# A change to a kernel

A Trainium2 kernel in raw Bass. Each change is traced through the code before it is run; then its result is given, and at the end why.

## The inputs

From the reference program:

~~~python
D_MODEL = 1024
BATCH = 1
SEQ = 256
DEPTH = 1
D_PLE = 256
D_ATTN = D_MODEL // 2
HEAD_DIM = 64
N_ATTN_HEADS = D_ATTN // HEAD_DIM
D_POOL = D_MODEL - D_ATTN
POOL_WINDOWS = (2, 4, 8, 16)
N_POOL_GROUPS = len(POOL_WINDOWS)
POOL_GROUP_DIM = D_POOL // N_POOL_GROUPS
D_MIX = D_ATTN + D_POOL
D_IN_PROJ = 3 * D_ATTN + D_POOL
MOBA_BLOCK = 256
MOBA_TOPK = 3
Q_CHUNK = 64
REL_BUCKETS = 32
REL_MAX_DIST = 128
N_EXPERT_GROUPS = 4
EXPERTS_PER_GROUP = 8
D_EXPERT = 512
TOP_K_INNER = 2
RMS_EPS = 1e-6
kernel_name = "hymba_moba_pool_hiermoe_block"
_drawn_inputs = setup_inputs
def setup_inputs(seed: int = 0) -> dict:
    key = jax.random.key(seed)
    ks = jax.random.split(key, 24)
    f32 = jnp.float32
    nrm = lambda k, shape, s: jax.random.normal(k, shape, f32) * s
    L, G, E = DEPTH, N_EXPERT_GROUPS, EXPERTS_PER_GROUP
    return {
        "x": nrm(ks[0], (BATCH, SEQ, D_MODEL), 1.0),
        "p": nrm(ks[1], (DEPTH, BATCH, SEQ, D_PLE), 1.0),
        "g_mix": 1.0 + nrm(ks[2], (L, D_MODEL), 0.05),
        "w_in": nrm(ks[3], (L, D_MODEL, D_IN_PROJ), D_MODEL ** -0.5),
        "w_pool": nrm(ks[4], (L, N_POOL_GROUPS, POOL_GROUP_DIM, POOL_GROUP_DIM), POOL_GROUP_DIM ** -0.5),
        "pool_scale": 1.0 + nrm(ks[5], (L, D_POOL), 0.1),
        "w_out": nrm(ks[6], (L, D_MIX, D_MODEL), D_MIX ** -0.5),
        "rel_bias": nrm(ks[7], (REL_BUCKETS, N_ATTN_HEADS), 0.5),
        "g_ffn": 1.0 + nrm(ks[8], (L, D_MODEL), 0.05),
        "w_r1": nrm(ks[9], (L, D_MODEL, G), D_MODEL ** -0.5),
        "b_r1": nrm(ks[10], (L, G), 0.01),
        "w_r2": nrm(ks[11], (L, G, D_MODEL, E), D_MODEL ** -0.5),
        "b_r2": nrm(ks[12], (L, G, E), 0.01),
        "w_gate": nrm(ks[13], (L, G, E, D_MODEL, D_EXPERT), D_MODEL ** -0.5),
        "w_up": nrm(ks[14], (L, G, E, D_MODEL, D_EXPERT), D_MODEL ** -0.5),
        "w_down": nrm(ks[15], (L, G, E, D_EXPERT, D_MODEL), D_EXPERT ** -0.5),
        "g_ple": 1.0 + nrm(ks[16], (L, D_MODEL), 0.05),
        "w_ple_proj": nrm(ks[17], (L, D_PLE, D_MODEL), D_PLE ** -0.5),
        "w_ple_gate": nrm(ks[18], (L, D_MODEL, D_MODEL), D_MODEL ** -0.5),
        "g_final": 1.0 + nrm(ks[19], (D_MODEL,), 0.05),
    }
def setup_inputs(seed=0):
    import zlib
    import numpy as np
    out = dict(_drawn_inputs(seed))
    spreads = {}
    factors = {'b_r1': 8.0, 'b_r2': 3.13, 'g_ple': 7.163}
    for name, (base, spread) in spreads.items():
        noise = np.random.default_rng([zlib.crc32(name.encode()), seed]).standard_normal(out[name].shape)
        drawn = base * np.exp(spread * noise) if base else spread * noise
        out[name] = __import__('jax').numpy.asarray(drawn.astype(out[name].dtype))
    for name, factor in factors.items():
        out[name] = (out[name] * factor).astype(out[name].dtype)
    return out
~~~

## The kernel

This version passes the check below. Parts that the changes do not touch are left out, as marked.

~~~python
from contextlib import ExitStack
import numpy as np
import concourse.bass as bass
from concourse import mybir
F32 = mybir.dt.float32
I32 = mybir.dt.int32
ALU = mybir.AluOpType
ACT = mybir.ActivationFunctionType
AX = mybir.AxisListType.X
P = 128
SEQ = 256
TILES = SEQ // P
D = 1024
HEADS, HEAD_DIM = 8, 64
D_ATTN = HEADS * HEAD_DIM
GROUPS, GROUP_EXPERTS, D_EXPERT = 4, 8, 512
EXPERTS = GROUPS * GROUP_EXPERTS
QUAD = 4
SLOTS = 32
QUADS_PER_STEP = 2
STEPS = EXPERTS // QUAD // QUADS_PER_STEP
PASSES = SEQ // SLOTS
D_PLE = 256
POOL_WINDOWS = (2, 4, 8, 16)
POOL_GROUPS = len(POOL_WINDOWS)
PAD = 16
BUCKETS, MAX_DIST = 32, 128
EPS = 1e-6
MASKED = -1e30
RING = 8
UNIT = 4096
W_IN_UNITS, W_OUT_UNITS, QUAD_UNITS = 4, 2, 12
EARLY = (2, 3, 4)
FIRST_EXPERT_UNIT = W_IN_UNITS + W_OUT_UNITS - len(EARLY)
STEP_UNITS = QUADS_PER_STEP * QUAD_UNITS
STEP_USES = STEP_UNITS // RING
EXPERT_UNITS = STEPS * STEP_UNITS
BIAS_ROW = 384
NO_SLOT = 1000.0
PLE_BANKS = ((4, 5), (6, 4))
C_IDENT, C_FLIP, C_EARLIER, C_ONES, C_SLOT, C_FIRST, C_EDGE = 0, 128, 256, 384, 512, 544, 576
C_KEPT = C_EDGE + POOL_GROUPS * PAD
def layer_kernel(nc, a, out):
    with ExitStack() as ctx:
        def sbuf(name, cols, dt=F32, rows=P):
            return ctx.enter_context(nc.sbuf_tensor(name, [rows, cols], dt))
        def sem(name):
            return ctx.enter_context(nc.semaphore(name))
        ring = ctx.enter_context(nc.sbuf_tensor("ring", [P, RING, UNIT], F32))
        x_sb = ctx.enter_context(nc.sbuf_tensor("x_sb", [P, TILES, D], F32))
        h_sb = ctx.enter_context(nc.sbuf_tensor("h_sb", [P, TILES, D], F32))
        hT = ctx.enter_context(nc.sbuf_tensor("hT", [P, 8, SEQ], F32))
# ... lines 53 to 57 left out
        gains = ctx.enter_context(nc.sbuf_tensor("gains", [P, 3, 8], F32))
        g_final = sbuf("g_final_sb", D)
        consts = sbuf("consts", C_KEPT)
        w_pool = ctx.enter_context(nc.sbuf_tensor("w_pool_sb", [P, POOL_GROUPS, P], F32))
        pool_scale = sbuf("pool_scale_sb", POOL_GROUPS)
        router = ctx.enter_context(nc.sbuf_tensor("router", [P, 8, GROUPS + EXPERTS], F32))
# ... lines 64 to 67 left out
        sum_sq = sbuf("sum_sq", 16)
        base = sbuf("base", 8)
        root = sbuf("root", 8)
        rstd = sbuf("rstd", 8)
        row_max = ctx.enter_context(nc.sbuf_tensor("row_max", [P, HEADS, TILES], F32))
        neg_max = ctx.enter_context(nc.sbuf_tensor("neg_max", [P, HEADS, TILES], F32))
        row_sum = ctx.enter_context(nc.sbuf_tensor("row_sum", [P, TILES, HEADS], F32))
        row_inv = ctx.enter_context(nc.sbuf_tensor("row_inv", [P, TILES, HEADS], F32))
        routing = sbuf("routing", 12 * TILES * EXPERTS)
        tiny = ctx.enter_context(nc.sbuf_tensor("tiny", [P, 16, TILES], F32))
        ranks = ctx.enter_context(nc.sbuf_tensor("ranks", [P, TILES, EXPERTS], F32))
# ... lines 79 to 82 left out
        earlier = consts[:, C_EARLIER:C_EARLIER + P]
# ... lines 84 to 101 left out
        ple = [v_area[:, :], hT[:, 0:4, :].rearrange("p c t -> p (c t)")]
# ... lines 103 to 123 left out
        scratch = attn_area[:, 0:1024]
        pT = attn_area[:, 1536:2048].rearrange("p (c t) -> p c t", c=2)
        p_sb = h_sb[:, 0, 512:1024].rearrange("p (t n) -> p t n", t=TILES)
        gateT = bias_area[:, :].rearrange("p (c t) -> p c t", c=8)
        mixT = hT
        psum = ctx.enter_context(nc.psum_tensor("psum", [P, 8, 512], F32))
        bias_dram = nc.dram_tensor("bias_by_distance", [HEADS, BIAS_ROW], F32, kind="Internal").ap()
# ... lines 131 to 140 left out
        squared, squared_vec, based, rooted, inverted, normed = map(
            sem, ("squared", "squared_vec", "based", "rooted", "inverted", "normed"))
# ... lines 143 to 151 left out
            sem, ("scores_ps", "scored", "exped", "probs_ps", "probs_sb"))
        attn_ps, attn_sb, attnT_ps, attnT_sb, mix_ps = map(
            sem, ("attn_ps", "attn_sb", "attnT_ps", "attnT_sb", "mix_ps"))
        logitsT_ps, logitsT_sb, logits_ps, exp_in, exp_out, chosen, rank_ps, routed = map(
            sem, ("logitsT_ps", "logitsT_sb", "logits_ps", "exp_in", "exp_out", "chosen", "rank_ps", "routed"))
        pT_ps, pT_sb, ple_ps, ple_sb = map(sem, ("pT_ps", "pT_sb", "ple_ps", "ple_sb"))
        open_ps, opened, final_x, final_out = map(
            sem, ("gate_logits_ps", "gate_opened", "final_x", "final_out"))
        names = ("selected", "sel_ready", "gath_ps", "xT_act", "xT_vec", "scat_ps", "scat_sb", "gate_ps", "silu_ready", "up_ps",
                 "hid_ready", "hidT_ps", "hidT_sb", "down_ps", "down_act", "down_vec", "scattered")
        early_in_0, early_in_1, early_in_2, early_in_3 = (sem(f"early_unit_in{i}") for i in range(4))
        x_added, copied_act = sem("x_added"), sem("copied_act")
        main_s = {n: sem("m_" + n) for n in names}
        more_s = {n: sem("o_" + n) for n in names}
# ... lines 166 to 175 left out
        p_dram = a["p"][0, 0].rearrange("(t p) n -> p t n", p=P)
        def ring_position(u, first_quad):
            return FIRST_EXPERT_UNIT + u + (len(EARLY) if first_quad and u < EARLY[0] else 0)
        def load_early(queue, which, experts, arrived):
            kind, part = divmod(EARLY[which], 4)
            for e in experts:
                places = early_place[which][e]
                n = 1024 // len(places)
                for i, place in enumerate(places):
                    queue.dma_start(place, (w_gate, w_up)[kind][0, part][:, e, n * i:n * i + n]).then_inc(arrived, 16)
        def broadcast(row):
            return row.rearrange("(o n) -> o n", o=1).broadcast_to([P, row.shape[0]])
        def unit(slot):
            return ring[:, slot, :]
        def expert_unit(slot):
            return unit(slot).rearrange("p (e n) -> p e n", e=QUAD)
        def squares(which, t):
            return 4 * which + 2 * t - (2 if which else 0)
        def half_of(v, t, half):
            return v[:, t, 512 * half:512 * half + 512]
        block = ctx.enter_context(nc.Block())
        @block.sync
        def _(sp):
            for t in range(TILES):
                sp.dma_start(x_sb[:, t, :], x_dram[t]).then_inc(x_in[t], 16)
            sp.dma_start(ident, a["consts"][:, 0:P]).then_inc(ident_in, 16)
            with nc.allow_non_contiguous_dma(reason="512 pairs of values"):
# ... lines 203 to 205 left out
            def load_w_in(i):
                sp.dma_start(unit(i), w_in[i]).then_inc(slot_in[i], 16)
# ... lines 208 to 227 left out
            for i in range(W_OUT_UNITS):
                s = W_IN_UNITS + i
                sp.dma_start(unit(s).rearrange("p (c n) -> p c n", c=4), w_out[1 - i]).then_inc(slot_in[s], 16)
            def load_step(step, quad0, arrived, free, base, units=range(STEP_UNITS), first_quad=False):
                for u in units:
                    q, i = divmod(u, QUAD_UNITS)
                    kind, part = divmod(i, 4)
                    w = (w_gate, w_up, w_down)[kind]
                    position = ring_position(u, first_quad)
                    sp.wait_ge(free, step * STEP_UNITS + position - base + 1)
                    sp.dma_start(expert_unit(position % RING), w[bass.ds(quad0 + q, 1), part][0]
                                 ).then_inc(arrived[position % RING], 16)
            in_ring = [u for u in range(STEP_UNITS) if u not in EARLY]
            load_step(0, 0, slot_in, ring_free, 0, in_ring[:RING], True)
            sp.wait_ge(ple_ps, 2 * TILES)
            sp.wait_ge(squared, squares(1, 1) + 2)
            load_early(sp, 1, range(QUAD), early_in_1)
            sp.wait_ge(x_added, 4)
            load_early(sp, 2, (0, 1), early_in_3)
            load_step(0, 0, slot_in, ring_free, 0, in_ring[RING:], True)
            with sp.Fori(1, STEPS) as step:
                load_step(step, step * QUADS_PER_STEP, slot_in, ring_free, 0)
            sp.wait_ge(routed, 1)
            with sp.If(sp.value_load(most_int[0:1, 0:1], min_val=0, max_val=SEQ) > SLOTS):
                sp.wait_ge(ring_free, RING + FIRST_EXPERT_UNIT + EXPERT_UNITS)
# ... lines 253 to 258 left out
                n = FIRST_EXPERT_UNIT + EXPERT_UNITS + i
                sp.wait_ge(ring_free, n + 1)
                sp.dma_start(unit(n % RING).rearrange("p (i n) -> p i n", i=2), w_ple_gate[i]
                             ).then_inc(slot_in[n % RING], 16)
            for t in range(TILES):
                for half in range(2):
                    sp.wait_ge(final_out, 2 * t + half + 1)
                    sp.dma_start(out_dram[t][:, 512 * half:512 * half + 512], half_of(h_sb, t, half)
                                 ).then_inc(out_done, 16)
            sp.wait_ge(out_done, 16 * 2 * TILES)
        @block.scalar
        def _(act):
            warmed = [0]
            def load_table(func):
                i = warmed[0]
                warmed[0] += 1
                act.activation(warm[:, i:i + 1], eps[:, 0:1], func)
            def square(which, t, half, source, ready, at):
                act.wait_ge(ready, at)
                n = squares(which, t) + half
                if n:
                    act.wait_ge(squared, n)
                column = 4 * which + 2 * t + half
                act.activation(scratch[:, 512 * half:512 * half + 512], source, ACT.Square,
                               accum_out=sum_sq[:, column:column + 1]).then_inc(squared, 1)
            def root_of(which, t):
                c = 2 * which + t
                if (which, t) == (0, 1):
                    act.wait_ge(squared_vec, 1)
                    part = eps[:, 0:1]
                else:
                    act.wait_ge(squared, squares(which, t) + 2)
                    act.wait_ge(based, max(c, 1))
                    part = base[:, c:c + 1]
                act.activation(root[:, c:c + 1], sum_sq[:, 2 * c + 1:2 * c + 2], ACT.Sqrt, scale=1.0 / D,
                               bias=part).then_inc(rooted, 1)
            def by_gain(which, dest, bank):
                for c in range(4):
                    last = act.activation(dest[:, c, :], psum[:, bank, P * c:P * c + P], ACT.Copy,
                                          scale=gains[:, which, c:c + 1])
                return last
            def turned_out(which, t, bank, dest):
                act.wait_ge(turned_ps, 4 * which + 2 * t + 1)
                by_gain(which, dest[:, 0:4, t * P:(t + 1) * P], bank).then_inc(turned_act, 1)
            act.wait_ge(vec, 1)
            load_table(ACT.Sqrt)
            for half in range(2):
                square(0, 0, half, half_of(x_sb, 0, half), x_in[0], 16)
            for t in range(TILES):
                root_of(0, t)
            act.wait_ge(inverted, 2)
            act.activation(h_sb[:, 1, :], x_sb[:, 1, :], ACT.Copy, scale=rstd[:, 1:2]).then_inc(scaled[1], 1)
            act.wait_ge(gains_in, 16)
            for t in range(TILES):
# ... lines 313 to 322 left out
            def exponents(h):
                act.wait_ge(scored, h + 1)
                if h >= 2:
                    act.wait_ge(probs_ps, h - 1)
                for t in range(TILES):
                    lo, hi = (0, 128) if t == 0 else (128, 384)
                    act.activation(probs[h % 2][:, lo:hi], scores[h % 2][:, lo:hi], ACT.Exp,
                                   bias=neg_max[:, h, t:t + 1], accum_out=row_sum[:, t, h:h + 1]).then_inc(exped, 1)
            def head_pair_out(pair):
                act.wait_ge(attnT_ps, pair + 1)
                act.copy(mixT[:, pair, :], psum[:, 7, 256:512]).then_inc(attnT_sb, 1)
# ... lines 334 to 351 left out
            def ple_out(t, half):
                act.wait_ge(ple_ps, 2 * t + half + 1)
                act.copy(ple[t][:, 512 * half:512 * half + 512], psum[:, PLE_BANKS[t][half], :]).then_inc(ple_sb, 1)
            act.wait_ge(later_gains_in, 32)
            for t in range(TILES):
# ... lines 357 to 363 left out
            for t in range(TILES):
                act.wait_ge(turned_ps, 4 + 2 * t + 2)
                act.wait_ge(inverted, 2 + t + 1)
                act.activation(h_sb[:, t, :], h_sb[:, t, :], ACT.Copy, scale=rstd[:, 2 + t:3 + t]).then_inc(normed, 1)
            ple_out(0, 0)
            ple_out(0, 1)
# ... lines 370 to 376 left out
            def moe_step(step, s):
                for q in range(QUADS_PER_STEP):
                    n = step * QUADS_PER_STEP + q
                    act.wait_ge(s["gath_ps"], n * 2 + 1)
                    by_gain(1, xT[:, 0:4, :], 6).then_inc(s["xT_act"], 1)
                    act.wait_ge(s["gate_ps"], n + 1)
                    act.activation(silu, psum[:, 4, :], ACT.Silu).then_inc(s["silu_ready"], 1)
                    act.wait_ge(s["hidT_ps"], n + 1)
                    act.copy(hiddenT[:, :, :], psum[:, 4, :].rearrange("p (c s) -> p c s", c=4)
                             ).then_inc(s["hidT_sb"], 1)
                    act.wait_ge(s["down_ps"], n + 1)
                    act.copy(down_sb[:, 0:512], psum[:, 6, :]).then_inc(s["down_act"], 1)
# ... lines 389 to 391 left out
            with act.If(act.value_load(most_int[0:1, 0:1], min_val=0, max_val=SEQ) > SLOTS):
                with act.Fori(0, PASSES - 1) as again:
                    with act.Fori(0, STEPS) as step:
                        moe_step(again * STEPS + step, more_s)
                act.wait_ge(more_s["scattered"], (PASSES - 1) * 2 * EXPERTS // QUAD)
                act.nop()
            load_table(ACT.Sqrt)
            for t in range(TILES):
                act.wait_ge(main_s["scattered"], 2 * EXPERTS // QUAD - 1 + t)
                act.copy(half_of(x_sb, t, 1), psum[:, 2 * t + 1, :]).then_inc(copied_act, 1)
            for t in range(TILES):
                turned_out(2, t, 4 + 2 * t, gateT)
            for t in range(TILES):
                for half in range(2):
                    square(2, t, half, half_of(x_sb, t, half), *((summed, 4 + t + 1), (copied_act, t + 1))[half])
                root_of(2, t)
            load_table(ACT.Sigmoid)
            for t in range(TILES):
                for half in range(2):
                    n = 2 * t + half
                    act.wait_ge(open_ps, n + 1)
                    act.wait_ge(inverted, 4 + t + 1)
                    act.activation(half_of(h_sb, t, half), psum[:, n, :], ACT.Sigmoid, scale=rstd[:, 4 + t:5 + t]
                                   ).then_inc(opened, 1)
                    if half:
                        load_table(ACT.Sqrt)
                    square(3, t, half, half_of(x_sb, t, half), final_x, n + 1)
                root_of(3, t)
                if t == 0:
                    load_table(ACT.Sigmoid)
        @block.gpsimd
        def _(pool):
            pool.memset(pool_area[:, 0:3 * width].rearrange("p (g t) -> p g t", g=3 * POOL_GROUPS)[:, :, 0:PAD], 0.0
                        ).then_inc(padded, 1)
            pool.wait_ge(bias_row_ready, 2)
            pool.dma_start(bias_dram[:, :], bias_row).then_inc(bias_out, 16)
            pool.wait_ge(bias_out, 16)
            skewed = bass.AP(tensor=bias_dram.tensor, offset=0, ap=[[1, P], [BIAS_ROW, HEADS], [1, SEQ]])
            pool.dma_start(bias_of, skewed).then_inc(bias_in, 16)
            pool.dma_start(p_sb, p_dram).then_inc(p_in, 16)
            pool.wait_ge(route_in, 16 * (3 + GROUPS))
            pool.tensor_copy(router[:, :, 0:GROUPS], r1_sb.rearrange("p i c g -> p (i c) g")
                             ).then_inc(router_ready, 1)
            for g in range(GROUPS):
                lo = GROUPS + g * GROUP_EXPERTS
                pool.tensor_copy(router[:, :, lo:lo + GROUP_EXPERTS],
                                 r2_sb[:, g, :, :].rearrange("p i (c e) -> p (i c) e", c=2)).then_inc(router_ready, 1)
            pool.wait_ge(consts_in, 16)
            pool.wait_ge(padded, 1)
            pool.wait_ge(z_act, 2)
            source, dest, n = u_pad, sum_a, 0
            for stage, w in enumerate(POOL_WINDOWS):
                half = w // 2
                pool.tensor_tensor(dest[:, stage:, PAD:], source[:, stage:, PAD:],
                                   source[:, stage:, PAD - half:PAD + SEQ - half], ALU.add).then_inc(pool_step, 1)
                n += 1
                pool.wait_ge(pool_step, n)
                sums = dest[:, stage, PAD:]
                pool.tensor_scalar(sums[:, PAD:], sums[:, PAD:], 1.0 / w, None, ALU.mult).then_inc(pool_step, 1)
                pool.tensor_tensor(sums[:, 0:PAD], sums[:, 0:PAD], edge[:, stage, :], ALU.mult).then_inc(pool_step, 1)
                n += 2
                pool.wait_ge(pool_step, n)
                pool.tensor_tensor(sums, sums, u_pad[:, stage, PAD:], ALU.subtract).then_inc(pooled, 1)
                source, dest = dest, (sum_b if dest is sum_a else sum_a)
            pool.wait_ge(pool_ps, POOL_GROUPS)
            load_early(pool, 0, (0, 1), early_in_0)
            pool.wait_ge(scored, HEADS)
            load_early(pool, 0, (2, 3), early_in_0)
            pool.dma_start(w_ple_sb, w_ple).then_inc(w_ple_in, 16)
            load_early(pool, 2, (2, 3), early_in_2)
            pool.wait_ge(main_s["scattered"], 2)
            pool.dma_start(g_final[:, :], broadcast(a["g_final"])).then_inc(tail_in, 16)
        @block.vector
        def _(dve):
            steps = [0]
            def done(ins):
                steps[0] += 1
                ins.then_inc(vec, 1)
                dve.wait_ge(vec, steps[0])
            dve.memset(filler, 0.0).then_inc(filler_ready, 1)
            done(dve.memset(eps[:, :], EPS))
            dve.memset(bias_row[:, SEQ:BIAS_ROW], MASKED).then_inc(bias_row_ready, 1)
            def base_of(which, t):
                c = 2 * which + t
                dve.wait_ge(squared, squares(which, t) + 1)
                dve.tensor_scalar(base[:, c:c + 1], sum_sq[:, 2 * c:2 * c + 1], 1.0 / D, EPS, ALU.mult, ALU.add
                                  ).then_inc(based, 1)
            def invert(which, t):
                c = 2 * which + t
                dve.wait_ge(rooted, c + 1)
                dve.reciprocal(rstd[:, c:c + 1], root[:, c:c + 1]).then_inc(inverted, 1)
                dve.wait_ge(inverted, c + 1)
                return rstd[:, c:c + 1]
            def by_gain(which, dest, bank):
                return dve.tensor_tensor(dest, psum[:, bank, :].rearrange("p (c s) -> p c s", c=4),
                                         gains[:, which, 4:8].unsqueeze(2).broadcast_to([P, 4, P]), ALU.mult)
            def turned_out(which, t, bank, dest):
                dve.wait_ge(turned_ps, 4 * which + 2 * t + 2)
                by_gain(which, dest[:, 4:8, t * P:(t + 1) * P], bank).then_inc(turned_vec, 1)
# ... lines 491 to 511 left out
            def biased(h):
                dve.wait_ge(scores_ps, h + 1)
                if h >= 2:
                    dve.wait_ge(exped, 2 * (h - 1))
                for t in range(TILES):
                    lo, hi = (0, 128) if t == 0 else (128, 384)
                    done(dve.tensor_tensor_reduce(scores[h % 2][:, lo:hi], psum[:, 4 + h % 2, lo:hi],
                                                  bias_of[:, h, 256 - (hi - lo):256], 1.0, 3 * MASKED, ALU.add,
                                                  ALU.max, row_max[:, h, t:t + 1]))
                dve.tensor_scalar(neg_max[:, h, :], row_max[:, h, :], -1.0, None, ALU.mult).then_inc(scored, 1)
# ... lines 522 to 558 left out
            def row(i):
                return small[:, i, :, :]
            def spread(v, n):
                return v.unsqueeze(2).broadcast_to([P, TILES, n])
# ... lines 563 to 573 left out
            def one_hot(values, n, top, dest, scratch, inverse=False):
                done(dve.tensor_reduce(top, values, AX, ALU.max))
                done(dve.tensor_tensor(dest, values, spread(top, n), ALU.is_equal))
                done(dve.tensor_tensor(dest, dest, first[:, 0:n].unsqueeze(1).broadcast_to([P, TILES, n]), ALU.mult))
                done(dve.tensor_reduce(scratch, dest, AX, ALU.max))
                done(dve.tensor_tensor(dest, dest, spread(scratch, n), ALU.not_equal if inverse else ALU.is_equal))
# ... lines 580 to 615 left out
            done(dve.tensor_reduce(most, psum[:, 7, 64:96], AX, ALU.max))
            def moe_step(step, quad0, s, moved_on=None, first_quad=False):
                if moved_on is not None:
                    dve.wait_ge(next_ranks, moved_on)
                for q in range(QUADS_PER_STEP):
                    n = step * QUADS_PER_STEP + q
                    e0 = (quad0 + q) * QUAD
                    def of_quad(v):
                        return v[:, :, bass.ds(e0, QUAD)].unsqueeze(3).broadcast_to([P, TILES, QUAD, SLOTS])
# ... lines 625 to 628 left out
                    if first_quad and q == 0:
                        work_out_gates()
                    dve.tensor_tensor(weighted, select, of_quad(gates), ALU.mult).then_inc(s["sel_ready"], 1)
                    dve.wait_ge(s["gath_ps"], n * 2 + 2)
                    by_gain(1, xT[:, 4:8, :], 7).then_inc(s["xT_vec"], 1)
# ... lines 634 to 636 left out
                    dve.wait_ge(s["up_ps"], n + 1)
                    dve.tensor_tensor(hidden, silu, psum[:, 5, :], ALU.mult).then_inc(s["hid_ready"], 1)
                    dve.wait_ge(s["down_ps"], n + 1)
                    dve.tensor_copy(down_sb[:, 512:1024], psum[:, 7, :]).then_inc(s["down_vec"], 1)
# ... lines 641 to 644 left out
            with dve.If(dve.value_load(most_int[0:1, 0:1], min_val=0, max_val=SEQ) > SLOTS):
                with dve.Fori(0, PASSES - 1) as again:
                    dve.tensor_scalar(ranks[:, :, :], ranks[:, :, :], float(-SLOTS), None, ALU.add
                                      ).then_inc(next_ranks, 1)
                    with dve.Fori(0, STEPS) as step:
                        moe_step(again * STEPS + step, step * QUADS_PER_STEP, more_s, again + 1)
                dve.wait_ge(more_s["scattered"], (PASSES - 1) * 2 * EXPERTS // QUAD)
                dve.nop()
            for t in range(TILES):
                dve.wait_ge(main_s["scattered"], 2 * EXPERTS // QUAD - 1 + t)
                dve.tensor_copy(half_of(x_sb, t, 0), psum[:, 2 * t, :]).then_inc(summed, 1)
            for t in range(TILES):
                turned_out(2, t, 5 + 2 * t, gateT)
            for t in range(TILES):
                base_of(2, t)
            for t in range(TILES):
                invert(2, t)
            dve.wait_ge(tail_in, 16)
            dve.wait_ge(ple_sb, 2 * TILES)
            for t in range(TILES):
                for half in range(2):
                    n = 2 * t + half
                    gate, x_half = half_of(h_sb, t, half), half_of(x_sb, t, half)
                    dve.wait_ge(opened, n + 1)
                    done(dve.tensor_tensor(gate, gate, ple[t][:, 512 * half:512 * half + 512], ALU.mult))
                    dve.tensor_tensor(x_half, x_half, gate, ALU.add).then_inc(final_x, 1)
                    if half == 0:
                        base_of(3, t)
                scale = invert(3, t)
                for half in range(2):
                    dve.scalar_tensor_tensor(out=half_of(h_sb, t, half), in0=half_of(x_sb, t, half), scalar=scale,
                                             in1=g_final[:, 512 * half:512 * half + 512], op0=ALU.mult,
                                             op1=ALU.mult).then_inc(final_out, 1)
        @block.tensor
        def _(pe):
            def pairs(v, t, c):
                i, c2 = divmod(c, 2)
                return v[:, t, 256 * i + c2:256 * i + 256:2]
            def turn(which, t, source):
                for c in range(8):
                    if c % 4 == 0 and which == 1:
                        pe.wait_ge(summed, 2 * t + c // 4 + 1)
                    elif c % 4 == 0:
                        pe.wait_ge(*((summed, 4 + t + 1), (copied_act, t + 1))[c // 4])
                    last = pe.transpose(psum[:, 4 + 2 * t + c // 4, P * (c % 4):P * (c % 4) + P],
                                        pairs(source, t, c), ident)
                    if (which, t, c) == (1, 0, 0):
                        last.then_inc(ring_free, 1)
                    if c % 4 == 3:
                        last.then_inc(turned_ps, 1)
            def stay_warm(bank, n):
                for _ in range(n):
                    pe.matmul(psum[:, bank, 0:P], filler, filler, start=True, stop=True)
# ... lines 698 to 706 left out
            pe.wait_ge(early_in, 32)
            pe.matmul(psum[0:HEADS, 7, 0:SEQ], rel_bias[:, :], bucket_of, start=True, stop=True).then_inc(bias_ps, 1)
            chunk_bank = {**{c: c // 2 for c in range(8)}, **{12 + g: 4 + g // 2 for g in range(4)}}
            order = [12, 13, 14, 15, 0, 1, 4, 5, 2, 3, 6, 7]
            w = [unit(i).rearrange("p (c n) -> p c n", c=2) for i in range(W_IN_UNITS)]
            def project(c, m):
                half = SEQ * (m % 2)
                return pe.matmul(psum[:, chunk_bank[m], half:half + SEQ], w[c // 2][:, c % 2, P * m:P * m + P],
                                 hT[:, c, :], start=(c == 0 and m % 2 == 0), stop=(c == 7), skip_group_check=True)
            def project_v(c, t):
                return pe.matmul(psum[:, 6 + t, :], hT[:, c, t * P:(t + 1) * P], w[c // 2][:, c % 2, 1024:1536],
                                 start=(c == 0), stop=(c == 7), skip_group_check=True)
# ... lines 719 to 731 left out
            def score(h):
                r = HEAD_DIM * (h % 2)
                q_h, k_h = (v[r:r + HEAD_DIM, h // 2, :] for v in (qT, kT))
                if h >= 2:
                    pe.wait_ge(scored, h - 1)
                pe.matmul(psum[:, 4 + h % 2, 0:128], q_h[:, 0:P], k_h[:, 0:P], start=True, stop=True)
                pe.matmul(psum[:, 4 + h % 2, 128:384], q_h[:, P:], k_h, start=True, stop=True).then_inc(scores_ps, 1)
            def mix(c, t, first_one, last_one):
                w_c = unit(W_IN_UNITS + 1 - c // 4).rearrange("p (c n) -> p c n", c=4)[:, c % 4, :]
                for half in range(2):
                    last = pe.matmul(psum[:, 2 * t + half, :], mixT[:, c, t * P:(t + 1) * P],
                                     w_c[:, 512 * half:512 * half + 512], start=first_one, stop=last_one,
                                     skip_group_check=True)
                    if last_one:
                        last.then_inc(mix_ps, 1)
            def turn_probs(h):
                pe.wait_ge(exped, 2 * (h + 1))
                if h >= 1:
                    pe.wait_ge(probs_sb, h)
                for i in range(3):
                    last = pe.transpose(psum[:, 6, P * i:P * i + P], probs[h % 2][:, P * i:P * i + P], ident)
                    if h + i == 0:
                        last.then_inc(ring_free, 1)
                last.then_inc(probs_ps, 1)
            def turn_pair(pair):
                pe.wait_ge(attn_sb, pair + 1)
                for t in range(TILES):
                    last = pe.transpose(psum[:, 7, 256 + P * t:256 + P * t + P],
                                        h_sb[:, t, pair * P:(pair + 1) * P], flip)
                last.then_inc(attnT_ps, 1)
            def attend(h):
                pe.wait_ge(probs_sb, h + 1)
                if h % 2 == 0 and h >= 2:
                    pe.wait_ge(attnT_sb, h // 2)
                o = psum[:, 7, 0:256].rearrange("p (t h d) -> p t h d", t=TILES, h=2)
                values = v_sb[:, :, h * HEAD_DIM:(h + 1) * HEAD_DIM]
                head_first = pe.matmul(o[:, 0, h % 2, :], probsT[h % 2][:, 0:P], values[:, 0, :], start=True, stop=True)
                if h == POOL_GROUPS - 1:
                    head_first.then_inc(ring_free, 1)
                pe.matmul(o[:, 1, h % 2, :], probsT[h % 2][:, P:2 * P], values[:, 0, :], start=True, stop=False)
                pe.matmul(o[:, 1, h % 2, :], probsT[h % 2][:, 2 * P:], values[:, 1, :], start=False, stop=True
                          ).then_inc(attn_ps, 1)
# ... lines 774 to 829 left out
            def embed(t, half, c):
                last = pe.matmul(psum[:, PLE_BANKS[t][half], :], pT[:, c, t * P:(t + 1) * P],
                                 w_ple_sb[:, c, 512 * half:512 * half + 512], start=(c == 0), stop=(c == 1))
                if c == 1:
                    last.then_inc(ple_ps, 1)
# ... lines 835 to 856 left out
            embed(1, 1, 1)
            def add_x(t, half):
                pe.matmul(psum[:, 2 * t + half, :], ident, half_of(x_sb, t, half), start=False, stop=False,
                          skip_group_check=True).then_inc(x_added, 1)
            add_x(0, 0)
            add_x(0, 1)
# ... lines 863 to 867 left out
            pe.matmul(psum[:, 7, 64:96], ones, taken[:, 0, :], start=True, stop=False)
            pe.matmul(psum[:, 7, 64:96], ones, taken[:, 1, :], start=False, stop=True).then_inc(rank_ps, 1)
            add_x(1, 0)
            pe.wait_ge(ple_sb, 2 * TILES)
            def moe_step(step, s, arrived, free, base, first_quad=False):
                def unit_in(u):
                    if first_quad and u in EARLY:
                        which = EARLY.index(u)
                        for arrived_early, n_parts in (((early_in_0, 4),), ((early_in_1, 4),),
                                                       ((early_in_2, 3), (early_in_3, 2)))[which]:
                            pe.wait_ge(arrived_early, 16 * n_parts)
                        return [[v[:, lo:lo + 512] for v in places for lo in range(0, v.shape[1], 512)]
                                for places in early_place[which]]
                    position = ring_position(u, first_quad)
                    pe.wait_ge(arrived[position % RING],
                               step * (16 * STEP_USES) + 16 * ((position - base) // RING + 1))
                    return [[expert_unit(position % RING)[:, e, lo:lo + 512] for lo in (0, 512)]
                            for e in range(QUAD)]
                def strips(bank, lhsT, w_u, part, start, stop, used_before):
                    for e in range(QUAD):
                        last = pe.matmul(psum[SLOTS * e:SLOTS * e + SLOTS, bank, :],
                                         lhsT[:, SLOTS * e:SLOTS * e + SLOTS], w_u[e][part],
                                         start=start, stop=stop, skip_group_check=True)
                        if used_before and e == 0:
                            last.then_inc(free, 1)
                    return last
                for q in range(QUADS_PER_STEP):
                    n = step * QUADS_PER_STEP + q
                    pe.wait_ge(s["selected"], n + 1)
                    for c in range(8):
                        for t in range(TILES):
                            last = pe.matmul(psum[:, 6 + c // 4, P * (c % 4):P * (c % 4) + P], pairs(h_sb, t, c),
                                             select[:, t, :, :], start=(t == 0), stop=(t == 1))
                        if c % 4 == 3:
                            last.then_inc(s["gath_ps"], 1)
                    if first_quad and q == 0:
                        add_x(1, 1)
                    pe.wait_ge(s["xT_act"], n + 1)
                    for kind, name in enumerate(("gate_ps", "up_ps")):
                        for i in range(4):
                            if (kind, i) == (0, 2):
                                pe.wait_ge(s["sel_ready"], n + 1)
                                for t in range(TILES):
# ... lines 911 to 924 left out
                        last = pe.transpose(psum[:, 4, P * c:P * c + P], hidden[:, P * c:P * c + P], ident)
                        if c == 0:
                            last.then_inc(free, 1)
                    last.then_inc(s["hidT_ps"], 1)
                    pe.wait_ge(s["hidT_sb"], n + 1)
                    for i in range(4):
                        w_u = unit_in(q * QUAD_UNITS + 8 + i)
                        for half in range(2):
                            last = strips(6 + half, hiddenT[:, i, :], w_u, half, i == 0, i == 3,
                                          half == 0 and i > 0)
                    last.then_inc(s["down_ps"], 1)
                    pe.wait_ge(s["down_act"], n + 1)
                    pe.wait_ge(s["down_vec"], n + 1)
# ... lines 938 to 955 left out
            for t in range(TILES):
                turn(2, t, x_sb)
            w_g = []
            for n in range(FIRST_EXPERT_UNIT + EXPERT_UNITS, FIRST_EXPERT_UNIT + EXPERT_UNITS + 2):
                pe.wait_ge(slot_in[n % RING], 16 * (n // RING + 1))
                w_g.append(unit(n % RING).rearrange("p (c n) -> p c n", c=4))
            for t in range(TILES):
                pe.wait_ge(turned_act, 5 + t)
                pe.wait_ge(turned_vec, 5 + t)
                for half in range(2):
                    for c in range(8):
                        last = pe.matmul(psum[:, 2 * t + half, :], gateT[:, c, t * P:(t + 1) * P],
                                         w_g[c // 4][:, c % 4, 512 * half:512 * half + 512],
                                         start=(c == 0), stop=(c == 7))
                    last.then_inc(open_ps, 1)
def constant_table():
    import math
    table = np.zeros((P, C_KEPT + SEQ), np.float32)
    table[:, C_IDENT:C_IDENT + P] = np.eye(P)
    table[:, C_EARLIER:C_EARLIER + P] = np.triu(np.ones((P, P)), 1)
    table[:, C_ONES:C_ONES + P] = 1.0
    table[:, C_SLOT:C_SLOT + SLOTS] = np.arange(SLOTS)
    table[:, C_FIRST:C_FIRST + EXPERTS] = EXPERTS - np.arange(EXPERTS)
    for g, w in enumerate(POOL_WINDOWS):
        table[:, C_EDGE + PAD * g:C_EDGE + PAD * (g + 1)] = 1.0 / np.minimum(np.arange(PAD) + 1, w)
    table[:, C_FLIP:C_FLIP + P] = np.eye(P)[::-1]
    distance = SEQ - 1 - np.arange(SEQ)
    exact = BUCKETS // 2
    far = np.log(np.maximum(distance, 1).astype(np.float32) / np.float32(exact))
    far = far / np.float32(math.log(MAX_DIST / exact)) * np.float32(BUCKETS - exact)
    bucket = np.where(distance < exact, distance, np.minimum(exact + far.astype(np.int32), BUCKETS - 1))
    table[bucket, C_KEPT + np.arange(SEQ)] = 1.0
    return table
INPUTS = ["x", "p", "g_mix", "w_in", "w_pool", "pool_scale", "w_out", "rel_bias", "g_ffn", "w_r1", "b_r1", "w_r2",
          "b_r2", "w_gate", "w_up", "w_down", "g_ple", "w_ple_proj", "w_ple_gate", "g_final"]
def kernel(**inputs):
# ... lines 992 to 995 left out
    for name in [*INPUTS, "consts"]:
        array = constant_table() if name == "consts" else np.ascontiguousarray(inputs[name])
        arrays[f"in_{name}"] = array
        aps[name] = nc.dram_tensor(f"in_{name}", array.shape, mybir.dt.from_np(array.dtype), kind="ExternalInput").ap()
    out = nc.dram_tensor("out_x", (1, SEQ, D), F32, kind="ExternalOutput").ap()
# ... lines 1001 to 1004 left out
~~~

## The check

Each version is built for the chip and then run in the instruction-level simulator with its race detector on. The run must end, and the outputs must be finite and agree with the reference within bounds. A version can fail by a data race, a semaphore race, a deadlock, NaN or inf, wrong values, a read of memory that it has not written, or a refusal by the build. The simulator fills memory that was never written with NaN and refuses most reads of bytes that still belong to an earlier tile. The race detector takes semaphore waits and drains, with what follows from them, as order. Queue order serves between TensorE's matmuls and transposes, except in the row-tile case below; on another engine it does not order a compute instruction's write after an earlier compute instruction's read, whatever the distance. It also counts as data races, when nothing orders them, two engines on one PSUM bank and 32-partition quadrant, reads included; two matmuls from different row tiles of one tiling mode into one bank and quadrant; and two Pool instructions in which different Q7 cores both read or both write the same 16 partitions, the cores being counted from each operand's start partition. A wait on an engine's compute instruction covers its earlier compute instructions. Most reads of SBUF or PSUM bytes last written under another tensor's name are refused, padding included.

## Change 1, to the kernel above

~~~diff
--- before.py
+++ after.py
@@ -37,6 +37,7 @@
 EXPERT_UNITS = STEPS * STEP_UNITS
 BIAS_ROW = 384
 NO_SLOT = 1000.0
+PIECES = ((0, 0, 512), (0, 512, 1024), (1, 0, 512), (1, 512, 768), (1, 768, 1024))
 PLE_BANKS = ((4, 5), (6, 4))
 C_IDENT, C_FLIP, C_EARLIER, C_ONES, C_SLOT, C_FIRST, C_EDGE = 0, 128, 256, 384, 512, 544, 576
 C_KEPT = C_EDGE + POOL_GROUPS * PAD
@@ -155,8 +156,8 @@
         logitsT_ps, logitsT_sb, logits_ps, exp_in, exp_out, chosen, rank_ps, routed = map(
             sem, ("logitsT_ps", "logitsT_sb", "logits_ps", "exp_in", "exp_out", "chosen", "rank_ps", "routed"))
         pT_ps, pT_sb, ple_ps, ple_sb = map(sem, ("pT_ps", "pT_sb", "ple_ps", "ple_sb"))
-        open_ps, opened, final_x, final_out = map(
-            sem, ("gate_logits_ps", "gate_opened", "final_x", "final_out"))
+        open_ps, opened, final_x, gained, final_out, final_out_act = map(
+            sem, ("gate_logits_ps", "gate_opened", "final_x", "gained", "final_out", "final_out_act"))
         names = ("selected", "sel_ready", "gath_ps", "xT_act", "xT_vec", "scat_ps", "scat_sb", "gate_ps", "silu_ready", "up_ps",
                  "hid_ready", "hidT_ps", "hidT_sb", "down_ps", "down_act", "down_vec", "scattered")
         early_in_0, early_in_1, early_in_2, early_in_3 = (sem(f"early_unit_in{i}") for i in range(4))
@@ -191,6 +192,8 @@
             return unit(slot).rearrange("p (e n) -> p e n", e=QUAD)
         def squares(which, t):
             return 4 * which + 2 * t - (2 if which else 0)
+        def sum_column(which, t, part):
+            return 2 if part == 2 else 4 * which + 2 * t + part
         def half_of(v, t, half):
             return v[:, t, 512 * half:512 * half + 512]
         block = ctx.enter_context(nc.Block())
@@ -239,11 +242,15 @@
                                  ).then_inc(arrived[position % RING], 16)
             in_ring = [u for u in range(STEP_UNITS) if u not in EARLY]
             load_step(0, 0, slot_in, ring_free, 0, in_ring[:RING], True)
+            sp.wait_ge(squared, squares(1, 1) + 2)
+            load_early(sp, 1, (0,), early_in_1)
+            sp.wait_ge(logitsT_ps, 1)
+            load_early(sp, 1, (2,), early_in_1)
             sp.wait_ge(ple_ps, 2 * TILES)
-            sp.wait_ge(squared, squares(1, 1) + 2)
-            load_early(sp, 1, range(QUAD), early_in_1)
-            sp.wait_ge(x_added, 4)
-            load_early(sp, 2, (0, 1), early_in_3)
+            load_early(sp, 1, (1, 3), early_in_1)
+            for t in range(TILES):
+                sp.wait_ge(x_added, 2 * t + 2)
+                load_early(sp, 2, (t,), early_in_3)
             load_step(0, 0, slot_in, ring_free, 0, in_ring[RING:], True)
             with sp.Fori(1, STEPS) as step:
                 load_step(step, step * QUADS_PER_STEP, slot_in, ring_free, 0)
@@ -262,7 +269,7 @@
                              ).then_inc(slot_in[n % RING], 16)
             for t in range(TILES):
                 for half in range(2):
-                    sp.wait_ge(final_out, 2 * t + half + 1)
+                    sp.wait_ge(*((final_out_act, 1) if (t, half) == (1, 0) else (final_out, min(2 * t + half + 1, 3))))
                     sp.dma_start(out_dram[t][:, 512 * half:512 * half + 512], half_of(h_sb, t, half)
                                  ).then_inc(out_done, 16)
             sp.wait_ge(out_done, 16 * 2 * TILES)
@@ -273,13 +280,13 @@
                 i = warmed[0]
                 warmed[0] += 1
                 act.activation(warm[:, i:i + 1], eps[:, 0:1], func)
-            def square(which, t, half, source, ready, at):
+            def square(which, t, part, source, ready, at):
                 act.wait_ge(ready, at)
-                n = squares(which, t) + half
+                n = squares(which, t) + part
                 if n:
                     act.wait_ge(squared, n)
-                column = 4 * which + 2 * t + half
-                act.activation(scratch[:, 512 * half:512 * half + 512], source, ACT.Square,
+                column = sum_column(which, t, part)
+                act.activation(scratch[:, 0:source.shape[1]], source, ACT.Square,
                                accum_out=sum_sq[:, column:column + 1]).then_inc(squared, 1)
             def root_of(which, t):
                 c = 2 * which + t
@@ -287,10 +294,12 @@
                     act.wait_ge(squared_vec, 1)
                     part = eps[:, 0:1]
                 else:
-                    act.wait_ge(squared, squares(which, t) + 2)
-                    act.wait_ge(based, max(c, 1))
+                    extra = int((which, t) == (3, 1))
+                    act.wait_ge(squared, squares(which, t) + 2 + extra)
+                    act.wait_ge(based, max(c, 1) + extra)
                     part = base[:, c:c + 1]
-                act.activation(root[:, c:c + 1], sum_sq[:, 2 * c + 1:2 * c + 2], ACT.Sqrt, scale=1.0 / D,
+                column = sum_column(which, t, 2 if (which, t) == (3, 1) else 1)
+                act.activation(root[:, c:c + 1], sum_sq[:, column:column + 1], ACT.Sqrt, scale=1.0 / D,
                                bias=part).then_inc(rooted, 1)
             def by_gain(which, dest, bank):
                 for c in range(4):
@@ -406,19 +415,22 @@
                     square(2, t, half, half_of(x_sb, t, half), *((summed, 4 + t + 1), (copied_act, t + 1))[half])
                 root_of(2, t)
             load_table(ACT.Sigmoid)
-            for t in range(TILES):
-                for half in range(2):
-                    n = 2 * t + half
-                    act.wait_ge(open_ps, n + 1)
-                    act.wait_ge(inverted, 4 + t + 1)
-                    act.activation(half_of(h_sb, t, half), psum[:, n, :], ACT.Sigmoid, scale=rstd[:, 4 + t:5 + t]
-                                   ).then_inc(opened, 1)
-                    if half:
-                        load_table(ACT.Sqrt)
-                    square(3, t, half, half_of(x_sb, t, half), final_x, n + 1)
-                root_of(3, t)
-                if t == 0:
-                    load_table(ACT.Sigmoid)
+            for n, (t, lo, hi) in enumerate(PIECES):
+                act.wait_ge(open_ps, n + 1)
+                act.wait_ge(inverted, 4 + t + 1)
+                act.activation(h_sb[:, t, lo:hi], psum[:, 2 * t + lo // 512, lo % 512:lo % 512 + hi - lo],
+                               ACT.Sigmoid, scale=rstd[:, 4 + t:5 + t]).then_inc(opened, 1)
+                if hi == D:
+                    load_table(ACT.Sqrt)
+                square(3, t, n - 2 * t, x_sb[:, t, lo:hi], final_x, n + 1)
+                if hi == D:
+                    root_of(3, t)
+                    if t == 0:
+                        load_table(ACT.Sigmoid)
+            act.wait_ge(gained, 1)
+            act.wait_ge(inverted, 8)
+            act.activation(half_of(h_sb, 1, 0), half_of(h_sb, 1, 0), ACT.Copy, scale=rstd[:, 7:8]
+                           ).then_inc(final_out_act, 1)
         @block.gpsimd
         def _(pool):
             pool.memset(pool_area[:, 0:3 * width].rearrange("p (g t) -> p g t", g=3 * POOL_GROUPS)[:, :, 0:PAD], 0.0
@@ -661,20 +673,28 @@
                 invert(2, t)
             dve.wait_ge(tail_in, 16)
             dve.wait_ge(ple_sb, 2 * TILES)
-            for t in range(TILES):
-                for half in range(2):
-                    n = 2 * t + half
-                    gate, x_half = half_of(h_sb, t, half), half_of(x_sb, t, half)
-                    dve.wait_ge(opened, n + 1)
-                    done(dve.tensor_tensor(gate, gate, ple[t][:, 512 * half:512 * half + 512], ALU.mult))
-                    dve.tensor_tensor(x_half, x_half, gate, ALU.add).then_inc(final_x, 1)
-                    if half == 0:
-                        base_of(3, t)
-                scale = invert(3, t)
-                for half in range(2):
-                    dve.scalar_tensor_tensor(out=half_of(h_sb, t, half), in0=half_of(x_sb, t, half), scalar=scale,
-                                             in1=g_final[:, 512 * half:512 * half + 512], op0=ALU.mult,
-                                             op1=ALU.mult).then_inc(final_out, 1)
+            for n, (t, lo, hi) in enumerate(PIECES):
+                gate, x_part = h_sb[:, t, lo:hi], x_sb[:, t, lo:hi]
+                dve.wait_ge(opened, n + 1)
+                done(dve.tensor_tensor(gate, gate, ple[t][:, lo:hi], ALU.mult))
+                dve.tensor_tensor(x_part, x_part, gate, ALU.add).then_inc(final_x, 1)
+                if lo == 0:
+                    base_of(3, t)
+                    if t == 1:
+                        dve.wait_ge(final_x, n + 1)
+                        dve.tensor_tensor(gate, x_part, g_final[:, lo:hi], ALU.mult).then_inc(gained, 1)
+                elif hi < D:
+                    dve.wait_ge(squared, squares(3, 1) + 2)
+                    dve.wait_ge(based, 7)
+                    column = sum_column(3, 1, 1)
+                    dve.scalar_tensor_tensor(out=base[:, 7:8], in0=sum_sq[:, column:column + 1], scalar=1.0 / D,
+                                             in1=base[:, 7:8], op0=ALU.mult, op1=ALU.add).then_inc(based, 1)
+                else:
+                    scale = invert(3, t)
+                    for half in range(t, 2):
+                        dve.scalar_tensor_tensor(out=half_of(h_sb, t, half), in0=half_of(x_sb, t, half), scalar=scale,
+                                                 in1=g_final[:, 512 * half:512 * half + 512], op0=ALU.mult,
+                                                 op1=ALU.mult).then_inc(final_out, 1)
         @block.tensor
         def _(pe):
             def pairs(v, t, c):
@@ -900,8 +920,8 @@
                                              select[:, t, :, :], start=(t == 0), stop=(t == 1))
                         if c % 4 == 3:
                             last.then_inc(s["gath_ps"], 1)
-                    if first_quad and q == 0:
-                        add_x(1, 1)
+                        if first_quad and (q, c) == (0, 3):
+                            add_x(1, 1)
                     pe.wait_ge(s["xT_act"], n + 1)
                     for kind, name in enumerate(("gate_ps", "up_ps")):
                         for i in range(4):
@@ -928,6 +948,8 @@
                     last.then_inc(s["hidT_ps"], 1)
                     pe.wait_ge(s["hidT_sb"], n + 1)
                     for i in range(4):
+                        if i:
+                            stay_warm(5, 5)
                         w_u = unit_in(q * QUAD_UNITS + 8 + i)
                         for half in range(2):
                             last = strips(6 + half, hiddenT[:, i, :], w_u, half, i == 0, i == 3,
@@ -959,15 +981,14 @@
             for n in range(FIRST_EXPERT_UNIT + EXPERT_UNITS, FIRST_EXPERT_UNIT + EXPERT_UNITS + 2):
                 pe.wait_ge(slot_in[n % RING], 16 * (n // RING + 1))
                 w_g.append(unit(n % RING).rearrange("p (c n) -> p c n", c=4))
-            for t in range(TILES):
+            for t, lo, hi in PIECES:
                 pe.wait_ge(turned_act, 5 + t)
                 pe.wait_ge(turned_vec, 5 + t)
-                for half in range(2):
-                    for c in range(8):
-                        last = pe.matmul(psum[:, 2 * t + half, :], gateT[:, c, t * P:(t + 1) * P],
-                                         w_g[c // 4][:, c % 4, 512 * half:512 * half + 512],
-                                         start=(c == 0), stop=(c == 7))
-                    last.then_inc(open_ps, 1)
+                for c in range(8):
+                    last = pe.matmul(psum[:, 2 * t + lo // 512, lo % 512:lo % 512 + hi - lo],
+                                     gateT[:, c, t * P:(t + 1) * P], w_g[c // 4][:, c % 4, lo:hi],
+                                     start=(c == 0 and lo % 512 == 0), stop=(c == 7), skip_group_check=True)
+                last.then_inc(open_ps, 1)
 def constant_table():
     import math
     table = np.zeros((P, C_KEPT + SEQ), np.float32)
~~~

### Trace

**1. Hunks in order.**
- `PIECES`: five (t, lo, hi) pieces; tile 1's second half is split at column 768.
- New semaphores `gained`, `final_out_act`.
- `sum_column`: part 2 maps to column 2 of `sum_sq`.
- SP: early loads split by expert, waits on `squared`, `logitsT_ps`, `ple_ps`, `x_added` 2 and 4.
- SP: output DMA waits on `final_out` / `final_out_act`.
- `square`: always writes `scratch[:, 0:width]`; column from `sum_column`.
- `root_of`: for (3,1) one more on `squared` and `based`, reads column 2.
- ACT tail: Sigmoid per piece from `psum[:, 2*t + lo//512, ...]`; final Copy on `h_sb[:,1,0:512]`.
- DVE tail: per piece; `gained`, extra `based` step on `base[:, 7:8]`.
- PE: `add_x(1, 1)` moved inside the `c` loop; `stay_warm(5, 5)` in the down loop.
- PE tail: matmuls per piece into banks 0 to 3.

**2. PE tail, banks by hand.** Bank is `2 * t + lo // 512`, columns `lo % 512 : lo % 512 + hi - lo`.
- n=0: bank 0, 0:512, `open_ps` 1.
- n=1: bank 1, 0:512, `open_ps` 2.
- n=2: bank 2, 0:512, `open_ps` 3.
- n=3: (1,512,768): bank 3, 0:256, `start` at c=0, `open_ps` 4.
- n=4: (1,768,1024): bank 3, 256:512, no `start` since 768 % 512 = 256, `open_ps` 5.

Does piece 4 accumulate onto stale MoE sums in bank 3? The Trainium skill page "PSUM — Partial Sum Buffer" states that a first matmul clears the written-bits over the whole bank on the quadrants it writes, and a later matmul without the flag overwrites where bits are clear. Piece 3's c=0 matmul writes 128 partitions and clears bank 3; columns 256:512 are not written again before piece 4. The values of piece 4 are therefore right.

**3. ACT read of bank 3 against PE piece 4.** ACT at n=3 runs `act.wait_ge(open_ps, n + 1)` = 4 and `act.wait_ge(inverted, 4 + t + 1)` = 6, then reads `psum[:, 3, 0:256]` on all 128 partitions. PE, after incrementing `open_ps` to 4, enters piece 4 with only `pe.wait_ge(turned_act, 5 + t)` and `pe.wait_ge(turned_vec, 5 + t)`, both 6 and already met at piece 2. It then writes `psum[:, 3, 256:512]` eight times on 128 partitions.

Does PE wait for ACT's read? PE's printed tail has no wait on `opened`, and the loop is printed whole with nothing left out between pieces.

Does ACT's read follow piece 4 through some chain? ACT's waits before the n=3 Sigmoid:
- `open_ps` up to 4.
- `inverted` up to 6, from DVE `invert(2, 1)`, which follows `rooted`, `squared`, `summed`, `turned_ps`; none follows PE's tail matmuls.
- `final_x` up to 3 (the n=2 square), which follows DVE's `opened` ≥ 3, which follows `open_ps` ≥ 3.
- `based` 6 and `squared` 12 in `root_of(3, 0)`, following `final_x` ≤ 2.

The highest PE point that any of these covers is piece 3's last matmul. Only `open_ps` ≥ 5 covers piece 4, and ACT waits for it at n=4, after the read. The same PSUM page states that two engines on one bank and quadrant collide even at disjoint columns, and the check counts that pairing as a data race. In the passing code each `open_ps` step owned a whole bank `n`, so this pairing is new. The PE write to bank 3 columns 256:512 and the ACT read of bank 3 columns 0:256 are unordered on every schedule.

**4. `squared` counts.** `squares(3, 0)` = 12 − 2 = 10, `squares(3, 1)` = 12. Parts are `n - 2*t`: 0, 1, 0, 1, 2. Waits are 10, 11, 12, 13, 14; results 11 to 15. `root_of(3, 1)` waits 12 + 2 + 1 = 15, which the last square gives. DVE waits `squares(3, 1) + 2` = 14 before reading column `sum_column(3,1,1)` = 15, written by the square that raises `squared` to 14. These agree.

**5. `scratch` overlap.** Both halves now write `scratch[:, 0:512]`. Every square with n > 0 waits `squared` ≥ n, its predecessor's completion, so ACT writes are ordered among themselves. The DVE square of (0,1) lies in left-out lines 491 to 511; its destination is not printed.

**6. Column 2 of `sum_sq`.** `root_of(0, 1)` reads column `sum_column(0,1,1)` = 3, as `2*c+1` did. ACT never squares (0,1). Any early use of column 2 precedes the late write through the `rooted`/`inverted` chain. The Sqrt reads column 2 after `squared` ≥ 15, so it is written before it is read.

**7. `based` counts.** `root_of` waits `max(c, 1)`: c=2 waits 2, so `base_of(0,0)` gives 1, (1,0) 2, (1,1) 3, (2,t) 4 and 5, (3,0) 6, (3,1) 7. The new `dve.wait_ge(based, 7)` closes the same-engine read of `base[:, 7:8]`; its increment makes 8, and `root_of(3, 1)` waits 7 + 1 = 8. The sum is col14/D + EPS + col15/D + col2/D, the full mean square. Both inputs start at partition 0 in SBUF, which is legal.

**8. `gained` and output.** At n=2 DVE waits `final_x` ≥ 3, covering the add that read `gate`, then writes `gate = x_part * g_final[:, 0:512]`; `tail_in` was waited earlier. ACT waits `gained` 1 and `inverted` 8 before scaling by `rstd[:, 7:8]`. `final_out` counts: two for t=0, one for `range(1, 2)`, total 3. SP waits 1, 2, then `final_out_act` 1, then min(4,3) = 3. For t=1 the write to `h_sb[:,1,512:1024]` follows `invert(3,1)` on `rooted` 8, which follows `final_x` 5. No count falls short.

**9. `stay_warm(5, 5)`.** It writes bank 5 after `pe.wait_ge(s["hidT_sb"], n + 1)`. That follows the transposes of `hidden`, which must follow DVE's read of bank 5 through `hid_ready`; the wait itself is in left-out lines 911 to 924. `filler` was first set at the start; its definition is in left-out lines. The next up group restarts bank 5 in left-out lines.

**10. `add_x(1, 1)` move.** It now runs after c=3 instead of c=7, into bank 3 with `start=False`. No wait lay between those two positions, and `pe.wait_ge(ple_sb, 2 * TILES)` precedes both. `x_added` still reaches 4.

**11. Early loads.** `early_place` is in left-out lines, so which bytes expert 0 and expert 2 overwrite cannot be traced. `x_added` 2 covers both reads of x tile 0, and 4 covers tile 1. Each `early_in_1` total is unchanged at four experts. A race here is possible but not shown by the printed lines.

**12. Weighing.** The counts in steps 4, 7 and 8 close, so a deadlock is unlikely, and the arithmetic is preserved. The unordered pair on bank 3 in step 3 is present on every schedule and rests wholly on printed lines. An unordered overwrite by the early loads of step 11 would also be a data race. The forecast is a PSUM bank conflict between PE's piece-4 matmuls and ACT's Sigmoid read of piece 3.

Verdict before the run: it fails with a data race (chance of passing: 4 in 100).

### Result

The version failed with a data race.

~~~text
PsumBankConflict: PSUM bank conflict (core 0): Activation READ(psum) and the earlier PE WRITE(psum) both use PSUM bank 3, partitions 0-31, and nothing orders them: the earlier instruction is PE instruction #1458 and engine Activation is only synchronized with PE instructions through #1450.
Prior Instruction I-2803 :  PE Matmult out=[dt.float32@psum_set+1792:[[4096, 128], [1, 256]]] in=[dt.float32@ring_set+20224:[[32768, 128], [1, 256]], dt.float32@bias_area_set+1920:[[2048, 128], [1, 128]]] start_tensor_calc=False stop_tensor_calc=True tile_size=(128, 128) tile_position=(0, 0)  update:S[gate_logits_ps]++1
Current Instruction I-777 : ACT Activation wait:S[inverted]>=6 out=[dt.float32@h_sb_set+1536:[[2048, 128], [1, 256]]] in=[dt.float32@psum_set+1536:[[4096, 128], [1, 256]], 0, dt.float32@rstd_set+5:[[8, 128], [1, 1]], 0] func=ActivationFunctionType.Sigmoid  update:S[gate_opened]++1
~~~

## Why change 1 failed

Another version passed the same check. Against the failing version:

~~~diff
--- before.py
+++ after.py
@@ -37,7 +37,7 @@
 EXPERT_UNITS = STEPS * STEP_UNITS
 BIAS_ROW = 384
 NO_SLOT = 1000.0
-PIECES = ((0, 0, 512), (0, 512, 1024), (1, 0, 512), (1, 512, 768), (1, 768, 1024))
+PIECES = ((0, 0, 512, 0), (0, 512, 1024, 1), (1, 0, 512, 2), (1, 512, 768, 3), (1, 768, 1024, 0))
 PLE_BANKS = ((4, 5), (6, 4))
 C_IDENT, C_FLIP, C_EARLIER, C_ONES, C_SLOT, C_FIRST, C_EDGE = 0, 128, 256, 384, 512, 544, 576
 C_KEPT = C_EDGE + POOL_GROUPS * PAD
@@ -415,10 +415,10 @@
                     square(2, t, half, half_of(x_sb, t, half), *((summed, 4 + t + 1), (copied_act, t + 1))[half])
                 root_of(2, t)
             load_table(ACT.Sigmoid)
-            for n, (t, lo, hi) in enumerate(PIECES):
+            for n, (t, lo, hi, bank) in enumerate(PIECES):
                 act.wait_ge(open_ps, n + 1)
                 act.wait_ge(inverted, 4 + t + 1)
-                act.activation(h_sb[:, t, lo:hi], psum[:, 2 * t + lo // 512, lo % 512:lo % 512 + hi - lo],
+                act.activation(h_sb[:, t, lo:hi], psum[:, bank, 0:hi - lo],
                                ACT.Sigmoid, scale=rstd[:, 4 + t:5 + t]).then_inc(opened, 1)
                 if hi == D:
                     load_table(ACT.Sqrt)
@@ -673,7 +673,7 @@
                 invert(2, t)
             dve.wait_ge(tail_in, 16)
             dve.wait_ge(ple_sb, 2 * TILES)
-            for n, (t, lo, hi) in enumerate(PIECES):
+            for n, (t, lo, hi, _) in enumerate(PIECES):
                 gate, x_part = h_sb[:, t, lo:hi], x_sb[:, t, lo:hi]
                 dve.wait_ge(opened, n + 1)
                 done(dve.tensor_tensor(gate, gate, ple[t][:, lo:hi], ALU.mult))
@@ -981,13 +981,15 @@
             for n in range(FIRST_EXPERT_UNIT + EXPERT_UNITS, FIRST_EXPERT_UNIT + EXPERT_UNITS + 2):
                 pe.wait_ge(slot_in[n % RING], 16 * (n // RING + 1))
                 w_g.append(unit(n % RING).rearrange("p (c n) -> p c n", c=4))
-            for t, lo, hi in PIECES:
+            for n, (t, lo, hi, bank) in enumerate(PIECES):
+                if n >= 4:
+                    pe.wait_ge(opened, n - 3)
                 pe.wait_ge(turned_act, 5 + t)
                 pe.wait_ge(turned_vec, 5 + t)
                 for c in range(8):
-                    last = pe.matmul(psum[:, 2 * t + lo // 512, lo % 512:lo % 512 + hi - lo],
+                    last = pe.matmul(psum[:, bank, 0:hi - lo],
                                      gateT[:, c, t * P:(t + 1) * P], w_g[c // 4][:, c % 4, lo:hi],
-                                     start=(c == 0 and lo % 512 == 0), stop=(c == 7), skip_group_check=True)
+                                     start=(c == 0), stop=(c == 7))
                 last.then_inc(open_ps, 1)
 def constant_table():
     import math
~~~

The tail splits tile 1's second half into two pieces that share bank 3. The index `psum[:, 2 * t + lo // 512, lo % 512:lo % 512 + hi - lo]` gives columns 0:256 for (1, 512, 768) and 256:512 for (1, 768, 1024). In the message these are offsets 1536 = 3 × 512 for the Sigmoid I-777 and 1792 = 1536 + 256 for the matmul I-2803.

The Sigmoid waits `act.wait_ge(open_ps, n + 1)` = 4, which covers PE through #1450. The last piece's eight matmuls end at #1458 and wait only on `turned_act` and `turned_vec`, both already met. In the earlier kernel each `open_ps` step owned a whole bank, so no matmul followed into the bank being read.

The rule is in the message and in the Trainium skill page "PSUM — Partial Sum Buffer": two engines on one bank and quadrant collide even at disjoint columns. By that page a chip raises `PSUM_COLLISION` and reads can return wrong data when the accesses overlap (not run).

The repair is a cure. `PIECES` moves the last piece to bank 0, and `pe.wait_ge(opened, n - 3)` = 1 holds it until the first Sigmoid has read bank 0. `start=(c == 0)` reopens that bank for the new group.

The trace in hindsight. The forecast was right, and for the right cause. Step 3 decided it: the Sigmoid waits `open_ps` 4 and `inverted` 6, matching `wait:S[inverted]>=6` on I-777, while the last piece writes bank 3 with no wait on `opened`.

Steps 5, 6, 9 and 11 rested partly on left-out lines: the DVE square, the early use of column 2, the `hid_ready` wait and `early_place`. The passing version keeps the shared `scratch`, column 2 of `sum_sq`, `stay_warm(5, 5)`, the moved `add_x(1, 1)` and the split early loads unchanged. Those doubts, including the possible race of step 11, are closed for the check; on a chip they are not run.

To carry over. When a matmul output is split into column pieces with a semaphore step per piece, compute the bank of each piece: a reader released after one piece collides with the next piece's matmuls in the same bank and quadrant, even at disjoint columns, when nothing orders the two. Check that the next piece waits for the last reader of the bank it uses, the same or another, or that the reader waits for all the bank's pieces.
